# A change to a kernel

A Trainium2 kernel in Tile. Each change is traced through the code before it is run; then its result is given, and at the end why.

## The inputs

From the reference program:

~~~python
D_MODEL = 1024
BATCH = 1
SEQ = 2048
DEPTH = 1
DEC_BATCH = 8
DEC_SEQ = 1
PAST_LEN = 16384
PAGE_SIZE = 128
BRANCH_WIDTH = D_MODEL // 2
SSM_WIDTH = BRANCH_WIDTH
SSM_GROUP = 16
SSM_GROUPS = SSM_WIDTH // SSM_GROUP
SSM_STATE = 64
POOL_WIDTH = BRANCH_WIDTH
POOL_WINDOWS = (2, 4, 8, 16)
POOL_GROUPS = len(POOL_WINDOWS)
POOL_GROUP_WIDTH = POOL_WIDTH // POOL_GROUPS
POOL_HIST = max(POOL_WINDOWS) - 1
N_MEM = 256
MEM_HEADS = 4
MEM_HEAD_DIM = BRANCH_WIDTH // MEM_HEADS
MEM_WIDTH = MEM_HEADS * MEM_HEAD_DIM
N_BRANCH = 3
IN_WIDTH = SSM_WIDTH + POOL_WIDTH + MEM_WIDTH + N_BRANCH * D_MODEL
D_FF = -(-(8 * D_MODEL) // (3 * 256)) * 256
RMS_EPS = 1e-6
DT_MIN = 1e-3
DT_MAX = 1e-1
kernel_name = "hybrid_s5_pool_memxattn_step"
~~~

The reference program's inputs, by name, type and shape:

~~~text
x_prompt: float32 [1, 2048, 1024]
x_sample: float32 [8, 1, 1024]
mem_prompt: float32 [1, 256, 1024]
cache_mem_k: float32 [1, 8, 256, 4, 128]
cache_mem_v: float32 [1, 8, 256, 4, 128]
state_ssm_re: float32 [1, 8, 32, 64]
state_ssm_im: float32 [1, 8, 32, 64]
state_pool: float32 [1, 8, 15, 512]
g_mix_pre: float32 [1, 1024]
g_mix_post: float32 [1, 1024]
g_ffn_pre: float32 [1, 1024]
g_ffn_post: float32 [1, 1024]
g_mem: float32 [1, 1024]
w_in: float32 [1, 1024, 4608]
w_kv: float32 [1, 1024, 1024]
ssm_lam_re: float32 [1, 32, 64]
ssm_lam_im: float32 [1, 32, 64]
ssm_log_dt: float32 [1, 32]
ssm_b_re: float32 [1, 32, 64, 16]
ssm_b_im: float32 [1, 32, 64, 16]
ssm_c_re: float32 [1, 32, 16, 64]
ssm_c_im: float32 [1, 32, 16, 64]
ssm_d: float32 [1, 512]
ssm_w_glu: float32 [1, 512, 512]
ssm_b_glu: float32 [1, 512]
pool_w: float32 [1, 4, 128, 128]
pool_scale: float32 [1, 512]
w_branch_up: float32 [1, 3, 512, 1024]
w_out: float32 [1, 1024, 1024]
w_ffn_in: float32 [1, 1024, 5632]
w_ffn_out: float32 [1, 2816, 1024]
~~~

## The kernel

This version passes the check below. Parts that the changes do not touch are left out, as marked.

~~~python
import math
from contextlib import ExitStack
import numpy as np
import concourse.bass as bass
import concourse.bacc as bacc
import concourse.tile as tile
from concourse import mybir
from concourse.bass_utils import run_bass_kernel_spmd
from concourse.masks import make_identity
F32 = mybir.dt.float32
F32R = mybir.dt.float32r
I32 = mybir.dt.int32
AF = mybir.ActivationFunctionType
ALU = mybir.AluOpType
AX = mybir.AxisListType.X
MUL, ADD, SUB = ALU.mult, ALU.add, ALU.subtract
P = 128
SEQ = 2048
DM = 1024
KD = DM // P
TQ = 512
NQ = SEQ // TQ
NCK = TQ // 4
NS = 8
QS = 1
BW = 512
NB = BW // P
DFF = 2816
NF = DFF // P
FCH = (6, 6, 5, 5)
FOFF = (0, 6, 12, 17)
NMEM = 256
NH = 4
W520 = TQ + NS
EPS = 1e-6
SCALE = P ** -0.5
GELU_K = 2.0 * math.sqrt(2.0 / math.pi)
MAGIC = 1.5 * 2.0 ** 23
TC_ARGS = {"schedule_with_timeline_sim": True}
AHEAD = 4
STEPS = (2, 3, 1, 1)
ON_POOL = ("us", "gl", "uq", "wk", "wv")
ORDER = ((1, 2, 0), (0, 1, 2), (0, 1, 2), (0, 1, 2))
def _weight_plan():
    us = [("us", i) for i in range(4)]
    glu = [("gl", i) for i in range(2)]
    proj = [("uq", 0), ("uq", 1), ("KT",), ("V",), ("uq", 2), ("uq", 3)]
    proj += [("up", 3), ("up", 2), ("up", 1), ("pw",), ("up", 0)]
    def gates(b):
        r = []
        for j in range(KD):
            if j % 2 == 0:
                r.append(("ub", b, j // 2))
            r.append(("gt", b, j))
        return r
    wo = [("wo", m) for m in range(KD)]
    ffn = []
    for c in range(len(FCH)):
        for f in range(FOFF[c], FOFF[c] + FCH[c]):
            ffn += [("fa", f), ("fb", f)]
        if c > 0:
            ffn += [("fo", c - 1, m) for m in range(KD)]
    ffn += [("fo", len(FCH) - 1, m) for m in range(KD)]
    seq = [("wk", h) for h in range(NH)] + [("wv", i) for i in range(4)] + us
    for q in range(NQ):
        if q > 0:
            seq += glu
        seq += proj
        for b in ORDER[q]:
            if q == 0 and b == 0:
                seq += glu
            seq += gates(b)
        seq += wo
        if q + 1 < NQ:
            seq += us
        seq += ffn
    return seq
_SEQ = _weight_plan()
_STORED = [k for k in dict.fromkeys(_SEQ) if k[0] not in ("KT", "V")]
_WIDX = {k: i for i, k in enumerate(_STORED)}
def _ncols(key):
    if key[0] == "pw":
        return NB * P
    if key[0] == "fo":
        return FCH[key[1]] * P
    return KD * P
def trunk(ctx, tc, nc, I, O):
    V, S, G, T = nc.vector, nc.scalar, nc.gpsimd, nc.tensor
    pool = ctx.enter_context(tc.tile_pool(name="sb", bufs=1))
    psp = ctx.enter_context(tc.tile_pool(name="ps", bufs=1, space=bass.MemoryType.PSUM))
    drp = ctx.enter_context(tc.tile_pool(name="dr", bufs=1, space=bass.MemoryType.DRAM))
    uid = [0]
    BUFS = {"h": 16, "br": 24, "acc": 8, "xr": 3, "U": 7, "G": 2, "PT": 4, "tmp": 7, "rb": 1, "rb2": 1,
            "ops": 4, "wr": 2, "wh": 4, "wl": 4}
    SIZE = {"tmp": 528, "ops": 512, "G": 512, "wr": 1024, "wh": 1024, "wl": 1024}
    def nm(tag):
        uid[0] += 1
        return f"{tag}_{uid[0]}"
    def slot(tag, dt=F32):
        n = nm(tag)
        return pool.tile([P, SIZE.get(tag, W520)], dt, tag=tag, name=n, bufs=BUFS[tag])
    def small(shape, tag, bufs=1, dt=F32):
        n = nm(tag)
        return pool.tile(shape, dt, tag=tag, name=n, bufs=bufs)
    def psum():
        n = nm("pa")
        return psp.tile([P, 512], F32, tag="pa", name=n, bufs=6)
    def psum2():
        n = nm("pb")
        return psp.tile([P, 512], F32, tag="pb", name=n, bufs=2)
    def dram(shape, name):
        return drp.tile(shape, F32, tag=name, name=name, bufs=1)
    def f(ap):
        return ap.bitcast(F32)
    def split(dst_hi, dst_lo, src, eng=None):
        S.activation(dst_hi, src, AF.Copy)
        (eng or V).tensor_tensor(dst_lo, src, f(dst_hi), SUB)
    def blocks(q):
        return [(0, 256), (256, 264)] if q == QS else [(0, 512)]
    def width(q):
        return W520 if q == QS else TQ
    ident = small([P, P], "ident")
# ... lines 123 to 136 left out
    for c in carry:
        V.memset(c, 0.0)
    d_kt = dram([P, NH * NMEM], "d_kt")
    d_v = dram([P, 2 * BW], "d_v")
    d_ops = dram([4, 7, P, 512], "d_ops")
    d_x2 = dram([NQ, KD, P, W520], "d_x2")
    d_qs = dram([NH * NS, P], "d_qs")
    d_ps = dram([NH * NS, NMEM], "d_ps")
    d_rb = dram([NQ, P, W520], "d_rb")
    background = []
    def step(n=1):
        while n > 0 and background:
            try:
                next(background[0])
                n -= 1
            except StopIteration:
                background.pop(0)
    def flush():
        step(1 << 30)
    seq = _SEQ
    wstate = {"emit": 0, "cur": 0, "buf": {}}
# ... lines 158 to 171 left out
    def wget(*key):
        i = wstate["cur"]
        assert seq[i] == key, (seq[i], key)
        while wstate["emit"] <= min(i + AHEAD, len(seq) - 1):
            w_emit(wstate["emit"])
            wstate["emit"] += 1
        wstate["cur"] += 1
        return wstate["buf"].pop(i)
    def mm3(out, wh, wl, rh, rl, start, stop):
        T.matmul(out, lhsT=wh, rhs=rh, start=start, stop=False)
        T.matmul(out, lhsT=wh, rhs=rl, start=False, stop=False)
        T.matmul(out, lhsT=wl, rhs=rh, start=False, stop=stop)
    def mmk(q, ps, w, act, off=0, first=True, last=True):
        hi, lo = w
        nk = len(act)
        bl = blocks(q)
        for k in range(nk):
            sl = slice(off + k * P, off + (k + 1) * P)
            st, sp = first and k == 0, last and k == nk - 1
            ah, al = act[k]
            for p_, (o, n) in zip(ps, bl):
                T.matmul(p_[:, :n], lhsT=hi[:, sl], rhs=ah[:, o:o + n], start=st, stop=False)
                T.matmul(p_[:, :n], lhsT=hi[:, sl], rhs=al[:, o:o + n], start=False, stop=False)
            for p_, (o, n) in zip(ps, bl):
                T.matmul(p_[:, :n], lhsT=lo[:, sl], rhs=ah[:, o:o + n], start=False, stop=sp)
    def pst(q):
        return [psum() for _ in blocks(q)]
    def each(q, ps):
        return [(p_[:, :n], slice(o, o + n)) for p_, (o, n) in zip(ps, blocks(q))]
    def rsqrt_core(d, v, n):
        a = slot("tmp")[:, :n]
        V.tensor_scalar(d.bitcast(I32), v.bitcast(I32), -0.5, float(0x5F3759DF), MUL, ADD)
        V.tensor_scalar(v, v, -0.5, None, MUL)
        for _ in range(3):
            V.tensor_tensor(a, d, d, MUL)
            V.tensor_tensor(a, a, v, MUL)
            V.scalar_tensor_tensor(d, a, 1.5, d, ADD, MUL)
    def rsqrt_mean(dst, sums, bl):
        for o, n in bl:
            ps = psum2()
            T.matmul(ps[:, :n], lhsT=ones, rhs=sums[:, o:o + n], start=True, stop=True)
            v = slot("tmp")[:, :n]
            V.tensor_scalar(v, ps[:, :n], 1.0 / DM, EPS, MUL, ADD)
            rsqrt_core(dst[:, o:o + n], v, n)
    def rsqrt_scaled(dst, sums, r, bl):
        for o, n in bl:
            ps = psum2()
            T.matmul(ps[:, :n], lhsT=ones, rhs=sums[:, o:o + n], start=True, stop=True)
            v = slot("tmp")[:, :n]
            d = dst[:, o:o + n]
            rr = r[:, o:o + n]
            V.tensor_tensor(v, rr, ps[:, :n], MUL)
            V.tensor_tensor(v, v, rr, MUL)
            V.tensor_scalar(v, v, 1.0 / DM, EPS, MUL, ADD)
            rsqrt_core(d, v, n)
            V.tensor_tensor(d, d, rr, MUL)
    def load_x(q, k):
        t = slot("xr")
        nc.sync.dma_start(t[:, :TQ], I["x_t"][q, :, k, :])
        if q == QS:
            nc.sync.dma_start(t[:, TQ:], I["xs_t"][:, k, :])
        return t
    def diagonal(rb, nt):
        d = small([P, 4], "diag", 2)
        for i in range(nt):
            t = slot("tmp")[:, :P]
            V.tensor_tensor(t, rb[:, i * P:(i + 1) * P], ident, MUL)
            V.tensor_reduce(d[:, i:i + 1], t, AX, ADD)
        return d
    def norm_first(h):
        st = slot("tmp")
        for k in range(KD):
            xt = slot("br")[:, :TQ]
            nc.sync.dma_start(xt, I["x_t"][0, :, k, :])
            hi, lo = slot("h", F32R), slot("h", F32R)
            gk = g_pre[:, k:k + 1]
            S.activation(hi[:, :TQ], xt, AF.Copy, scale=gk)
            V.scalar_tensor_tensor(lo[:, :TQ], xt, gk, f(hi[:, :TQ]), MUL, SUB)
            h.append((hi, lo))
            sq = st if k == 0 else slot("tmp")
            S.activation(sq[:, :TQ], xt, AF.Square)
            if k > 0:
                G.tensor_tensor(st[:, :TQ], st[:, :TQ], sq[:, :TQ], ADD)
        rb = slot("rb2")
        rsqrt_mean(rb, st, [(0, TQ)])
        return rb
    def normed(q, ps):
        if q > 0:
            return each(q, ps)
        t = slot("tmp")
        V.tensor_tensor(t[:, :TQ], rb0[:, :TQ], ps[0], MUL)
        return [(t[:, :TQ], slice(0, TQ))]
    def norm_stats(q):
        n = width(q)
        st = slot("tmp")
# ... lines 267 to 276 left out
        rb = slot("rb")
# ... lines 278 to 280 left out
    def norm_apply(q, h):
        n = width(q)
        rb = slot("rb")
        nc.sync.dma_start(rb[:, :n], d_rb[q, :, :n])
        for k in range(KD):
            xt = load_x(q, k)
            t = slot("tmp")
            V.scalar_tensor_tensor(t[:, :n], xt[:, :n], g_pre[:, k:k + 1], rb[:, :n], MUL, MUL)
            hi, lo = slot("h", F32R), slot("h", F32R)
            split(hi[:, :n], lo[:, :n], t[:, :n])
            h.append((hi, lo))
            yield
    def mem_kv():
        mt = [slot("br") for _ in range(4)]
        for i in range(4):
            nc.sync.dma_start(mt[i][:, :512], I["mem_t"][:, i, :])
        st, sq = slot("tmp"), slot("tmp")
        S.activation(st[:, :512], mt[0][:, :512], AF.Square)
        for i in range(1, 4):
            sq = slot("tmp")
            S.activation(sq[:, :512], mt[i][:, :512], AF.Square)
            V.tensor_tensor(st[:, :512], st[:, :512], sq[:, :512], ADD)
        V.tensor_tensor(st[:, :256], st[:, :256], st[:, 256:512], ADD)
        mh, ml = [], []
        for i in range(4):
            hi, lo = slot("br", F32R), slot("br", F32R)
            for j in range(2):
                sl = slice(j * NMEM, (j + 1) * NMEM)
                gk = g_mem[:, 2 * i + j:2 * i + j + 1]
                S.activation(hi[:, sl], mt[i][:, sl], AF.Copy, scale=gk)
                V.scalar_tensor_tensor(lo[:, sl], mt[i][:, sl], gk, f(hi[:, sl]), MUL, SUB)
                mh.append(hi[:, sl])
                ml.append(lo[:, sl])
        rb = slot("rb")
        rsqrt_mean(rb, st, [(0, NMEM)])
        rv = diagonal(rb, 2)
        for hh in range(NH):
            wh, wl = wget("wk", hh)
            ps = psum()
            for k in range(KD):
                sl = slice(k * P, (k + 1) * P)
                mm3(ps[:, :NMEM], wh[:, sl], wl[:, sl], mh[k], ml[k], k == 0, k == KD - 1)
            t = slot("tmp")
            V.tensor_tensor(t[:, :NMEM], rb[:, :NMEM], ps[:, :NMEM], MUL)
            nc.sync.dma_start(d_kt[:, hh * NMEM:(hh + 1) * NMEM], t[:, :NMEM])
            nc.sync.dma_start(O["mk"][:, hh, :], t[:, :NMEM])
        pv = [psum() for _ in range(2)]
        for i in range(4):
            wh, wl = wget("wv", i)
            for kk in range(2):
                k = 2 * i + kk
                sl = slice(kk * BW, (kk + 1) * BW)
                for m in range(2):
                    ms = slice(m * P, (m + 1) * P)
                    T.matmul(pv[m], lhsT=mh[k][:, ms], rhs=wh[:, sl], start=k == 0, stop=False)
                    T.matmul(pv[m], lhsT=mh[k][:, ms], rhs=wl[:, sl], start=False, stop=False)
                    T.matmul(pv[m], lhsT=ml[k][:, ms], rhs=wh[:, sl], start=False, stop=k == KD - 1)
        for m in range(2):
            t = slot("tmp")
            S.activation(t[:, :BW], pv[m], AF.Copy, scale=rv[:, m:m + 1])
            nc.sync.dma_start(d_v[:, m * BW:(m + 1) * BW], t[:, :BW])
            nc.sync.dma_start(O["mv"][:, m, :], t[:, :BW])
    def exp_precise(dst, src, n):
        k, r, p = (slot("tmp")[:, :n] for _ in range(3))
        V.tensor_scalar(k, src, 1.0 / math.log(2.0), MAGIC, MUL, ADD)
        V.tensor_scalar(k, k, -MAGIC, None, ADD)
        V.tensor_scalar(k, k, -126.0, 127.0, ALU.max, ALU.min)
        V.scalar_tensor_tensor(r, k, -0.693359375, src, MUL, ADD)
        V.scalar_tensor_tensor(r, k, 2.12194440e-4, r, MUL, ADD)
        V.tensor_scalar(p, r, 1.0 / 5040.0, None, MUL)
        for c in (1.0 / 720, 1.0 / 120, 1.0 / 24, 1.0 / 6, 0.5, 1.0):
            V.scalar_tensor_tensor(p, p, c, r, ADD, MUL)
        V.tensor_scalar(k.bitcast(I32), k, float(2 ** 23), float(127 * 2 ** 23), MUL, ADD)
        V.scalar_tensor_tensor(dst, p, 1.0, k, ADD, MUL)
    def sincos(sn, cs, th, n):
        k, h2, p = (slot("tmp")[:, :n] for _ in range(3))
# ... lines 357 to 380 left out
    def s5_params():
        lam = small([P, 3, 16], "lam")
        nc.sync.dma_start(lam, I["lam"])
        lr, li, ld = (lam[:, i, :] for i in range(3))
        w = small([P, 12, 16], "s5w")
        dt_, mag, den, fr, fi, t0, t1, zr = (w[:, i, :] for i in range(8))
        exp_precise(dt_, ld, 16)
        th = slot("tmp")[:, :144].rearrange("p (a b) -> p a b", a=9)
        ex = small([P, 2, 16], "ex")
        V.tensor_tensor(ex[:, 0, :], lr, dt_, MUL)
        V.tensor_scalar(ex[:, 1, :], ex[:, 0, :], 4.0, None, MUL)
        V.tensor_tensor(th[:, 0, :], li, dt_, MUL)
        for m in range(1, 9):
            V.tensor_scalar(th[:, m, :], th[:, 0, :], float(2 ** m), None, MUL)
        mg = small([P, 2, 16], "mg")
        exp_precise(mg.rearrange("p a b -> p (a b)"), ex.rearrange("p a b -> p (a b)"), 32)
        V.tensor_copy(r4, mg[:, 1, :])
        sn, cs = small([P, 9, 16], "sn"), small([P, 9, 16], "cs")
        fl = "p a b -> p (a b)"
        sincos(sn.rearrange(fl), cs.rearrange(fl), th.rearrange(fl), 144)
        ap = small([P, 4, 2, 16], "apow")
        for k in range(4):
            apow[k + 1] = (ap[:, k, 0, :], ap[:, k, 1, :])
        ar, ai = apow[1]
        V.tensor_tensor(ar, mg[:, 0, :], cs[:, 0, :], MUL)
        V.tensor_tensor(ai, mg[:, 0, :], sn[:, 0, :], MUL)
        def cmul(o, x, y):
            V.tensor_tensor(t0, x[0], y[0], MUL)
            V.tensor_tensor(t1, x[1], y[1], MUL)
            V.tensor_tensor(o[0], t0, t1, SUB)
            V.tensor_tensor(t0, x[0], y[1], MUL)
            V.tensor_tensor(t1, x[1], y[0], MUL)
            V.tensor_tensor(o[1], t0, t1, ADD)
        cmul(apow[2], apow[1], apow[1])
        cmul(apow[3], apow[2], apow[1])
        cmul(apow[4], apow[2], apow[2])
        V.tensor_tensor(t0, lr, lr, MUL)
        V.tensor_tensor(t1, li, li, MUL)
        V.tensor_tensor(den, t0, t1, ADD)
        V.reciprocal(den, den)
        am1 = zr
        V.tensor_scalar(am1, ar, -1.0, None, ADD)
        V.tensor_tensor(t0, am1, lr, MUL)
        V.tensor_tensor(t1, ai, li, MUL)
        V.tensor_tensor(fr, t0, t1, ADD)
        V.tensor_tensor(fr, fr, den, MUL)
        V.tensor_tensor(t0, ai, lr, MUL)
        V.tensor_tensor(t1, am1, li, MUL)
        V.tensor_tensor(fi, t0, t1, SUB)
        V.tensor_tensor(fi, fi, den, MUL)
        return fr, fi, sn, cs
    def s5_operators(pre):
        fr, fi, sn, cs = pre
        dpp = small([P, 16], "dpp")
        nc.sync.dma_start(dpp, I["d_pp"])
        eye = small([P, 16], "eye")
        nc.sync.dma_start(eye, I["eye16"])
        def bc(a, g):
            return a[:, 4 * g:4 * g + 4].unsqueeze(2).to_broadcast([P, 4, 16])
        for g in range(4):
            yield
            bt = slot("tmp")
            nc.sync.dma_start(bt[:, :256], I["bc_s5"][:, g, :])
            pr = bt[:, :256].rearrange("p (w r c) -> p w r c", w=4, r=4)
            br_, bi_, cr_, ci_ = (pr[:, i] for i in range(4))
            wk = slot("tmp")
            wv = wk[:, :512].rearrange("p (w r c) -> p w r c", w=8, r=4)
            t0, t1, bbr, bbi = (wv[:, i] for i in range(4))
            V.tensor_tensor(t0, br_, bc(fr, g), MUL)
            V.tensor_tensor(t1, bi_, bc(fi, g), MUL)
            V.tensor_tensor(bbr, t0, t1, SUB)
            V.tensor_tensor(t0, bi_, bc(fr, g), MUL)
            V.tensor_tensor(t1, br_, bc(fi, g), MUL)
            V.tensor_tensor(bbi, t0, t1, ADD)
            Bc = [slot("tmp"), slot("tmp")]
# ... lines 456 to 460 left out
                V.tensor_tensor(t0, bbr, bc(a_r, g), MUL)
                V.tensor_tensor(t1, bbi, bc(a_i, g), MUL)
                V.tensor_tensor(Bv[0][:, :, 3 - k, :], t0, t1, SUB)
                V.tensor_tensor(t0, bbi, bc(a_r, g), MUL)
                V.tensor_tensor(t1, bbr, bc(a_i, g), MUL)
                V.tensor_tensor(Bv[1][:, :, 3 - k, :], t0, t1, ADD)
            yield
            BD = [slot("br"), slot("br")]
            for c in range(2):
                bd = BD[c][:, :512].rearrange("p (r h s c) -> p r h (s c)", r=4, h=2, s=4)
                V.memset(BD[c][:, :512], 0.0)
                bsrc = Bc[c][:, :256].rearrange("p (r x) -> p r x", r=4)
                for h in range(2):
                    sl = slice(64 * h, 64 * h + 64)
                    S.activation(bd[sl, :, h, :], bsrc[sl], AF.Copy)
                ps = psum2()
                for i in range(4):
                    T.transpose(ps[:, i * P:(i + 1) * P], BD[c][:, i * P:(i + 1) * P], ident)
                ev = slot("br")
                S.activation(ev[:, :512], ps, AF.Copy)
                nc.sync.dma_start(d_ops[g, c], ev[:, :512])
            V.tensor_scalar(t1, ci_, -1.0, None, MUL)
            ps = psum2()
            for i in range(4):
                o = ps[:, i * 16:(i + 1) * 16]
                T.matmul(o, lhsT=BD[0][:, i * P:(i + 1) * P], rhs=cr_[:, i, :], start=True, stop=False)
                T.matmul(o, lhsT=BD[1][:, i * P:(i + 1) * P], rhs=t1[:, i, :], start=False, stop=True)
            kt = slot("tmp")
            ktv = kt[:, :64].rearrange("p (r c) -> p r c", r=4)
            dg = kt[:, 64:128].rearrange("p (r c) -> p r c", r=4)
            V.tensor_tensor(dg, dpp[:, 4 * g:4 * g + 4].unsqueeze(2).to_broadcast([P, 4, 16]),
                            eye.unsqueeze(1).to_broadcast([P, 4, 16]), MUL)
            V.tensor_tensor(ktv, dg, ps[:, :64].rearrange("p (r c) -> p r c", r=4), ADD)
            tp = slot("br")
            V.memset(tp[:, :512], 0.0)
            tpv = tp[:, :512].rearrange("p (r t h c) -> p r h t c", r=4, h=2, t=4)
            for h in range(2):
                for t in range(4):
                    n = 16 * (t + 1)
                    src = 64 * h + 16 * (3 - t)
                    nc.sync.dma_start(tpv[64 * h:64 * h + n, :, h, t, :], ktv[src:src + n])
            nc.sync.dma_start(d_ops[g, 2], tp[:, :512])
            yield
            Wc = [slot("tmp"), slot("tmp")]
            Wv = [t[:, :256].rearrange("p (r s c) -> p r s c", r=4, s=4) for t in Wc]
            for t in range(4):
                a_r, a_i = apow[t + 1]
                V.tensor_tensor(t0, cr_, bc(a_r, g), MUL)
                V.tensor_tensor(t1, ci_, bc(a_i, g), MUL)
                V.tensor_tensor(Wv[0][:, :, t, :], t0, t1, SUB)
                V.tensor_tensor(t0, cr_, bc(a_i, g), MUL)
                V.tensor_tensor(t1, ci_, bc(a_r, g), MUL)
                V.tensor_tensor(t0, t0, t1, ADD)
                V.tensor_scalar(Wv[1][:, :, t, :], t0, -1.0, None, MUL)
            for c in range(2):
                wd = slot("br")
                V.memset(wd[:, :512], 0.0)
                wdv = wd[:, :512].rearrange("p (r t h c) -> p r h t c", r=4, h=2, t=4)
                wsrc = Wc[c][:, :256].rearrange("p (r t c) -> p r t c", r=4, t=4)
                for h in range(2):
                    sl = slice(64 * h, 64 * h + 64)
                    S.activation(wdv[sl, :, h], wsrc[sl], AF.Copy)
                nc.sync.dma_start(d_ops[g, 3 + c], wd[:, :512])
            yield
            tc_, ts_ = slot("br"), slot("br")
            u0 = slot("tmp")
            u1 = slot("tmp")
            C3 = tc_[:, :512].rearrange("p (r n) -> p r n", r=4)
            S3 = ts_[:, :512].rearrange("p (r n) -> p r n", r=4)
            sl4 = slice(4 * g, 4 * g + 4)
            V.tensor_copy(C3[:, :, 0], cs[:, 2, sl4])
            V.tensor_copy(S3[:, :, 0], sn[:, 2, sl4])
# ... lines 533 to 541 left out
                G.tensor_tensor(C3[:, :, n:2 * n], a0, a1, SUB)
                G.tensor_tensor(a0, sl_, cb, MUL)
                G.tensor_tensor(a1, cl, sb_, MUL)
                G.tensor_tensor(S3[:, :, n:2 * n], a0, a1, ADD)
            nc.sync.dma_start(d_ops[g, 5], tc_[:, :512])
            nc.sync.dma_start(d_ops[g, 6], ts_[:, :512])
            yield "done"
    def ssm_project(q, h):
        ps = [psum() for _ in range(4)]
        pss = psum2() if q == QS else None
        for i in range(4):
            wh, wl = wget("us", i)
            for kk in range(2):
                k = 2 * i + kk
                sl = slice(kk * BW, (kk + 1) * BW)
                hi, lo = h[k]
                st, sp = k == 0, k == KD - 1
                outs = [(ps[s], slice(s * P, (s + 1) * P)) for s in range(4)]
                if pss is not None:
                    outs.append((pss[:NS, :], slice(TQ, W520)))
                for o, cs_ in outs:
                    T.matmul(o, lhsT=hi[:, cs_], rhs=wh[:, sl], start=st, stop=False)
                    T.matmul(o, lhsT=hi[:, cs_], rhs=wl[:, sl], start=False, stop=False)
                    T.matmul(o, lhsT=lo[:, cs_], rhs=wh[:, sl], start=False, stop=sp)
        U = [slot("U") for _ in range(4)]
        rs = diagonal(rb0, 4) if q == 0 else None
        for s in range(4):
            for g in range(4):
                dst = U[g][:, :512].rearrange("p (x s c) -> p x s c", x=8, s=4)[:, :, s, :]
                src = ps[s][:, g * P:(g + 1) * P].rearrange("p (x c) -> p x c", x=8)
                S.activation(dst, src, AF.Copy, scale=1.0 if rs is None else rs[:, s:s + 1])
        us = None
        if pss is not None:
            us = slot("U")[:NS, :BW]
            S.activation(us, pss[:NS, :], AF.Copy)
        return U, us
    def s5_group(q, g, U, us, out):
        def op(i):
            t = slot("ops")
            nc.sync.dma_start(t, d_ops[g, i])
            return t
# ... lines 583 to 601 left out
        t0, t1 = slot("tmp")[:, :512], slot("tmp")[:, :512]
# ... lines 603 to 617 left out
        t0, t1 = slot("tmp")[:, :512], slot("tmp")[:, :512]
# ... lines 619 to 621 left out
        V.tensor_tensor(t3, gi, Cs, MUL)
        yield
        v3 = lambda a: a.rearrange("p (r n) -> p r n", r=4)
        gs = slice(4 * g, 4 * g + 4)
        for dst, a, b, o, cy in ((gr, t0, t1, SUB, carry[0]), (gi, t2, t3, ADD, carry[1])):
            V.tensor_copy(v3(dst)[:, :, 0], cy[:, gs])
            V.tensor_tensor(v3(dst)[:, :, 1:P], v3(a)[:, :, 0:P - 1], v3(b)[:, :, 0:P - 1], o)
            V.tensor_tensor(cy[:, gs], v3(a)[:, :, P - 1], v3(b)[:, :, P - 1], o)
        Tp, Wre, Wim = op(2), op(3), op(4)
        py = psum2()
        pyv = py.rearrange("p (t r x) -> p r t x", t=4, r=4)
        t3d = lambda a: a.rearrange("p (t x) -> p t x", t=4)
        for i in range(4):
            sl = slice(i * P, (i + 1) * P)
            T.matmul(pyv[:, i], lhsT=Ut[:, sl], rhs=t3d(Tp[:, sl]), start=True, stop=False)
            T.matmul(pyv[:, i], lhsT=gr[:, sl], rhs=t3d(Wre[:, sl]), start=False, stop=False)
            T.matmul(pyv[:, i], lhsT=gi[:, sl], rhs=t3d(Wim[:, sl]), start=False, stop=True)
        yield
        y = slot("tmp")[:, :512]
        gelu(y, py)
        if q == QS:
            ysT = sample_out(g, samp, Tp, Wre, Wim)
        yield
        pt = psum2()
        for t in range(4):
            T.transpose(pt[:, t * P:(t + 1) * P], y[:, t * P:(t + 1) * P], ident)
        yT = slot("U")
        S.activation(yT[:, :TQ], pt, AF.Copy)
        if q == QS:
            V.tensor_copy(yT[:, TQ:W520], ysT)
        out.append(yT)
        yield
    def s5(q, U, us, out):
        for g in range(4):
            yield from s5_group(q, g, U[g], us, out)
    def gelu(dst, src):
        S.activation(dst, src, AF.Square)
        V.tensor_scalar(dst, dst, 0.044715, 1.0, MUL, ADD)
        V.tensor_tensor(dst, dst, src, MUL)
        S.activation(dst, dst, AF.Sigmoid, scale=GELU_K)
        V.tensor_tensor(dst, dst, src, MUL)
# ... lines 663 to 675 left out
        h0 = small([P, 2, 4, NS], "h0", 1)
# ... lines 677 to 697 left out
    def sample_out(g, samp, Tp, Wre, Wim):
        ut, h0 = samp
        py = psum2()
# ... lines 701 to 712 left out
        return ysT
    def glu(q, yT):
        n = width(q)
        act = []
# ... lines 717 to 735 left out
    def pool_project(q, m, h):
        n = width(q)
        w = wget("up", m)
        ps = pst(q)
        mmk(q, ps, w, h)
        pbt = slot("tmp")
        pb = pbt[:, :528].rearrange("p (s c) -> p s c", s=4)
        for p_, (o, nn) in zip(ps, blocks(q)):
            ns = min(nn, TQ) // P
            s0 = o // P
            src = p_[:, :ns * P].rearrange("p (s c) -> p s c", c=P)
            if q == 0:
                V.tensor_tensor(pb[:, :, 4:132], rb0[:, :TQ].rearrange("p (s c) -> p s c", c=P), src, MUL)
            else:
                S.activation(pb[:, s0:s0 + ns, 4:132], src, AF.Copy)
        V.tensor_copy(pb[:, :, 0:4], hist[:, m])
        V.tensor_copy(hist[:, m], pb[:, :, 128:132])
        win = 2 << m
        A = slot("tmp")[:, :528].rearrange("p (s c) -> p s c", s=4)
        G.tensor_tensor(A[:, 1:4, 0:132], pb[:, 1:4, 0:132], pb[:, 0:3, 0:132], ADD)
        G.tensor_tensor(A[:, 0, 1:132], pb[:, 0, 1:132], pb[:, 3, 0:131], ADD)
        if m >= 1:
            B = slot("tmp")[:, :528].rearrange("p (s c) -> p s c", s=4)
            G.tensor_tensor(B[:, 2:4, 1:132], A[:, 2:4, 1:132], A[:, 0:2, 1:132], ADD)
            G.tensor_tensor(B[:, 0:2, 1:132], A[:, 0:2, 1:132], A[:, 2:4, 0:131], ADD)
            A = B
        if m >= 2:
            B = slot("tmp")[:, :528].rearrange("p (s c) -> p s c", s=4)
            G.tensor_tensor(B[:, :, 2:132], A[:, :, 2:132], A[:, :, 1:131], ADD)
            A = B
        if m >= 3:
            B = slot("tmp")[:, :528].rearrange("p (s c) -> p s c", s=4)
            G.tensor_tensor(B[:, :, 4:132], A[:, :, 4:132], A[:, :, 2:130], ADD)
            A = B
        if q == 0:
            V.tensor_tensor(A[:, :, 4:8], A[:, :, 4:8], ptab[:, m], MUL)
        pd = slot("tmp")
        V.scalar_tensor_tensor(pd[:, :TQ].rearrange("p (s c) -> p s c", s=4), A[:, :, 4:132], 1.0 / win,
                               pb[:, :, 4:132], MUL, SUB)
        if q == QS:
            hs = small([P, NS, 16], "hs", 1)
            nc.sync.dma_start(hs[:, :, 0:15], I["sp_t"][:, m])
            V.tensor_copy(hs[:, :, 15], ps[-1][:, 256:264])
            nc.sync.dma_start(O["sp"][:, m], hs[:, :, 1:16])
            sm = small([P, NS], "sm", 2)
            V.tensor_reduce(sm, hs[:, :, 16 - win:16], AX, ADD)
            V.scalar_tensor_tensor(pd[:, TQ:W520], sm, 1.0 / win, hs[:, :, 15], MUL, SUB)
        hi, lo = slot("br", F32R), slot("br", F32R)
        split(hi[:, :n], lo[:, :n], pd[:, :n])
        return hi, lo
    def pool_mix(q, m, pd, w):
        ps = pst(q)
        mmk(q, ps, w, [pd], off=m * P)
        hi, lo = slot("br", F32R), slot("br", F32R)
        sc = pscale[:, m:m + 1]
        for p_, sl in each(q, ps):
            S.activation(hi[:, sl], p_, AF.Copy, scale=sc)
            V.scalar_tensor_tensor(lo[:, sl], p_, sc, f(hi[:, sl]), MUL, SUB)
        return hi, lo
    def q_project(q, m, h, qs):
        w = wget("uq", m)
        ps = pst(q)
        mmk(q, ps, w, h)
        hi, lo = slot("br", F32R), slot("br", F32R)
        for p_, sl in normed(q, ps):
            e = min(sl.stop, TQ)
            nn = e - sl.start
            S.activation(hi[:, sl.start:e], p_[:, :nn], AF.Copy)
            V.tensor_tensor(lo[:, sl.start:e], p_[:, :nn], f(hi[:, sl.start:e]), SUB)
        if q == QS:
            V.tensor_copy(qs[:, m, :], ps[-1][:, 256:264])
        return hi, lo
    def scores(q, m, qt, KT):
        hi, lo = qt
        ks = slice(m * NMEM, (m + 1) * NMEM)
        es = []
        for half in range(2):
# ... lines 813 to 823 left out
            for j in range(2):
                sl = slice(j * NMEM, (j + 1) * NMEM)
                S.activation(e[:, sl], ps[:, sl], AF.Exp, bias=mx[:, j:j + 1], scale=SCALE, accum_out=mx[:, 2 + j:3 + j])
            V.reciprocal(mx[:, 4:6], mx[:, 2:4])
            for j in range(2):
                sl = slice(j * NMEM, (j + 1) * NMEM)
                S.activation(e[:, sl], e[:, sl], AF.Copy, scale=mx[:, 4 + j:5 + j])
            es.append(e)
        return es
    def attend(q, m, es, Vw):
        pp = [psum2() for _ in range(2)]
        for half in range(2):
            for j in range(2):
                s = 2 * half + j
                for mt in range(2):
                    T.transpose(pp[mt][:, s * P:(s + 1) * P],
                                es[half][:, j * NMEM + mt * P:j * NMEM + (mt + 1) * P], ident)
        pT = [slot("PT", F32R) for _ in range(4)]
        for mt in range(2):
            split(pT[2 * mt][:, :TQ], pT[2 * mt + 1][:, :TQ], pp[mt])
        po = psum()
        for mt in range(2):
            vs = slice(mt * BW + m * P, mt * BW + (m + 1) * P)
            mm3(po, Vw[0][:, vs], Vw[1][:, vs], pT[2 * mt][:, :TQ], pT[2 * mt + 1][:, :TQ], mt == 0, mt == 1)
        oh, ol = slot("br", F32R), slot("br", F32R)
        split(oh[:, :TQ], ol[:, :TQ], po)
        return oh, ol
    def sample_attention(qs, o_mem):
        pt = psum2()
        T.transpose(pt[:NH * NS, :P], qs.rearrange("p h b -> p (h b)"), ident)
        qrow = small([NH * NS, P], "qrow")
        S.activation(qrow, pt[:NH * NS, :P], AF.Copy)
# ... lines 856 to 868 left out
        pp = psum2()
        for mt in range(2):
# ... lines 871 to 882 left out
        for b in range(NS):
            for hp in range(2):
# ... lines 885 to 890 left out
                V.tensor_reduce(os_[:, b, 2 * hp:2 * hp + 2], vc[:, :512].rearrange("p (h m) -> p h m", h=2), AX, ADD)
                yield
        for m in range(NH):
            hi, lo = o_mem[m]
            split(hi[:, TQ:W520], lo[:, TQ:W520], os_[:, :, m])
        yield
    def projections(q, h, br):
        qs = small([P, NH, NS], "qs") if q == QS else None
        o_mem, pd, es, qt = [], {}, {}, []
        ns = 2 if q == 0 else 0
        qt.append(q_project(q, 0, h, qs))
        step(ns)
        qt.append(q_project(q, 1, h, qs))
        KT = wget("KT")
        es[0] = scores(q, 0, qt[0], KT)
        Vw = wget("V")
        step(ns)
        qt.append(q_project(q, 2, h, qs))
        o_mem.append(attend(q, 0, es[0], Vw))
        es[1] = scores(q, 1, qt[1], KT)
        step(ns)
        qt.append(q_project(q, 3, h, qs))
        if q == QS:
            background.append(sample_attention(qs, o_mem))
            step(2)
        o_mem.append(attend(q, 1, es[1], Vw))
        es[2] = scores(q, 2, qt[2], KT)
        step(ns)
        pd[3] = pool_project(q, 3, h)
        o_mem.append(attend(q, 2, es[2], Vw))
        es[3] = scores(q, 3, qt[3], KT)
        step(ns)
        pd[2] = pool_project(q, 2, h)
        o_mem.append(attend(q, 3, es[3], Vw))
        step(ns)
        pd[1] = pool_project(q, 1, h)
        step(ns)
        w = wget("pw")
        pd[0] = pool_project(q, 0, h)
        step(ns)
        o_pool = {}
        for m in (3, 2, 1, 0):
            o_pool[m] = pool_mix(q, m, pd[m], w)
        br[1] = [o_pool[m] for m in range(NB)]
        br[2] = o_mem
    def gates(q, b, first, last, h, ob, acc, out):
        n = width(q)
        wub = None
        for j in range(KD):
            if j % 2 == 0:
                wub = wget("ub", b, j // 2)
            wg = wget("gt", b, j)
            pg = pst(q)
            mmk(q, pg, wg, h)
            pu = pst(q)
            mmk(q, pu, wub, ob, off=(j % 2) * NB * P)
            step(STEPS[q])
            if first:
                acc.append(slot("acc"))
            t = acc[j] if first else slot("tmp")
            for (g_, sl), (u_, _) in zip(normed(q, pg), each(q, pu)):
                S.activation(t[:, sl], g_, AF.Sigmoid)
                V.tensor_tensor(t[:, sl], t[:, sl], u_, MUL)
            if not first:
                (V if last else G).tensor_tensor(acc[j][:, :n], acc[j][:, :n], t[:, :n], ADD)
            if last:
                hi, lo = slot("br", F32R), slot("br", F32R)
                split(hi[:, :n], lo[:, :n], acc[j][:, :n])
                out.append((hi, lo))
    def out_project(q, mg):
        n = width(q)
        z, st = [], slot("tmp")
        for m in range(KD):
            w = wget("wo", m)
            ps = pst(q)
            mmk(q, ps, w, mg)
            zt = slot("acc")
            sq = st if m == 0 else slot("tmp")
            for p_, sl in each(q, ps):
                S.activation(sq[:, sl], p_, AF.Square)
                S.activation(zt[:, sl], p_, AF.Copy, scale=g_post[:, m:m + 1])
            if m > 0:
                V.tensor_tensor(st[:, :n], st[:, :n], sq[:, :n], ADD)
            z.append(zt)
            step()
        return z, st
    def residual(q, z, st):
        n = width(q)
        rb = slot("rb")
        rsqrt_mean(rb, st, blocks(q))
        st2 = slot("tmp")
        h2 = []
        for k in range(KD):
            xt = load_x(q, k)
            zk = z[k][:, :n]
            V.tensor_tensor(zk, zk, rb[:, :n], MUL)
            G.tensor_tensor(zk, zk, xt[:, :n], ADD)
            nc.sync.dma_start(d_x2[q, k, :, :n], zk)
            hi, lo = slot("h", F32R), slot("h", F32R)
            gk = g_fpre[:, k:k + 1]
            S.activation(hi[:, :n], zk, AF.Copy, scale=gk)
            V.scalar_tensor_tensor(lo[:, :n], zk, gk, f(hi[:, :n]), MUL, SUB)
            h2.append((hi, lo))
            sq = st2 if k == 0 else slot("tmp")
            S.activation(sq[:, :n], zk, AF.Square)
            if k > 0:
                V.tensor_tensor(st2[:, :n], st2[:, :n], sq[:, :n], ADD)
        rb2 = slot("rb2")
        rsqrt_mean(rb2, st2, blocks(q))
        return h2, rb2
    def ffn_in(q, c, h2, rb2):
        n = width(q)
        out = []
        for fi in range(FOFF[c], FOFF[c] + FCH[c]):
            wa = wget("fa", fi)
            pa = pst(q)
            mmk(q, pa, wa, h2)
            wb = wget("fb", fi)
            pb = pst(q)
            mmk(q, pb, wb, h2)
            t, sg = slot("tmp"), slot("tmp")
            for a_, sl in each(q, pa):
                V.tensor_tensor(t[:, sl], rb2[:, sl], a_, MUL)
            S.activation(sg[:, :n], t[:, :n], AF.Sigmoid)
            G.tensor_tensor(t[:, :n], t[:, :n], sg[:, :n], MUL)
            for b_, sl in each(q, pb):
                V.tensor_tensor(t[:, sl], t[:, sl], b_, MUL)
            hi, lo = slot("br", F32R), slot("br", F32R)
            split(hi[:, :n], lo[:, :n], t[:, :n])
            out.append((hi, lo))
            step()
        return out
    def ffn_out(q, c, ft, z, last):
        n = width(q)
        st = slot("tmp") if last else None
        for m in range(KD):
            w = wget("fo", c, m)
            ps = pst(q)
            mmk(q, ps, w, ft)
            if c == 0:
                z.append(slot("acc"))
            for p_, sl in each(q, ps):
                if c == 0:
                    S.activation(z[m][:, sl], p_, AF.Copy)
                else:
                    V.tensor_tensor(z[m][:, sl], z[m][:, sl], p_, ADD)
            if last:
                sq = st if m == 0 else slot("tmp")
                S.activation(sq[:, :n], z[m][:, :n], AF.Square)
                if m > 0:
                    V.tensor_tensor(st[:, :n], st[:, :n], sq[:, :n], ADD)
            if m % 2:
                step()
        return st
    def finish(q, z, st, rb2):
        n = width(q)
        rb = slot("rb")
        rsqrt_scaled(rb, st, rb2, blocks(q))
        yield
        for k in range(KD):
# ... lines 1051 to 1056 left out
            if q == QS:
                nc.sync.dma_start(O["ys_t"][:, k, :], z[k][:, TQ:W520])
            yield
    def run(*gens):
        for gen in gens:
            for _ in gen:
                pass
    def s5_first(U, yT):
        pre = s5_params()
        yield
        ops = s5_operators(pre)
        for g in range(4):
            for mark in ops:
                yield
                if mark == "done":
                    break
            yield from s5_group(0, g, U[g], None, yT)
    h = []
    mem_kv()
    rb0 = norm_first(h)
    yT = []
    U, us = ssm_project(0, h)
    background.append(s5_first(U, yT))
    for q in range(NQ):
        br = [None] * 3
        if q > 0:
            br[0] = glu(q, yT)
            step(1)
        projections(q, h, br)
        acc, mg = [], []
        for i, b in enumerate(ORDER[q]):
# ... lines 1088 to 1090 left out
            if b == 2 and q == QS:
                flush()
            if i == 1 and q + 1 < NQ:
                background.append(norm_stats(q + 1))
            gates(q, b, i == 0, i == 2, h, br[b], acc, mg)
        flush()
        h = []
        if q + 1 < NQ:
            background.append(norm_apply(q + 1, h))
        z, st = out_project(q, mg)
        flush()
        h2, rb2 = residual(q, z, st)
        if q + 1 < NQ:
            U, us = ssm_project(q + 1, h)
            yT = []
            background.append(s5(q + 1, U, us, yT))
        z = []
        prev = ffn_in(q, 0, h2, rb2)
        for c in range(1, len(FCH)):
            cur = ffn_in(q, c, h2, rb2)
            ffn_out(q, c - 1, prev, z, False)
            prev = cur
        flush()
        if q + 1 < NQ:
            h = []
            background.append(norm_apply(q + 1, h))
        st = ffn_out(q, len(FCH) - 1, prev, z, True)
        flush()
        background.append(finish(q, z, st, rb2))
# ... lines 1120 to 1123 left out
_OUTS = {
# ... lines 1125 to 1127 left out
def _pack(a):
# ... lines 1129 to 1131 left out
    def kt(w):
        k = w.shape[0] // P
        return w.reshape(k, P, -1).transpose(1, 0, 2).reshape(P, -1)
# ... lines 1135 to 1189 left out
    d["eye16"] = c(np.tile(np.eye(16, dtype=np.float32), (8, 1)))
# ... lines 1191 to 1196 left out
def kernel(**inputs):
    arrays = _pack({k: np.asarray(v) for k, v in inputs.items()})
    nc = bacc.Bacc("TRN2", target_bir_lowering=False, num_devices=1)
    I = {k: nc.dram_tensor("in_" + k, v.shape, F32, kind="ExternalInput").ap() for k, v in arrays.items()}
    O = {k: nc.dram_tensor("out_" + k, s, F32, kind="ExternalOutput").ap() for k, s in _OUTS.items()}
# ... lines 1202 to 1208 left out
    pp = o["pp"].transpose(3, 2, 1, 0).reshape(16, BW)[1:].reshape(1, 1, 15, BW)
    mk = o["mk"].transpose(2, 1, 0).reshape(1, 1, NMEM, NH, P)
    mv = o["mv"].reshape(P, 2, NH, P).transpose(1, 0, 2, 3).reshape(1, 1, NMEM, NH, P)
    hs = [o["hs"][:, i].reshape(2, 64, 16, NS).transpose(3, 2, 0, 1).reshape(1, NS, 32, 64) for i in range(2)]
# ... lines 1213 to 1215 left out
~~~

## The check

Each version is built for the chip and then run in the instruction-level simulator with its race detector on. The run must end, and the outputs must be finite and agree with the reference within bounds. A version can fail by a data race, a semaphore race, a deadlock, NaN or inf, wrong values, a read of memory that it has not written, or a refusal by the build. The simulator fills memory that was never written with NaN and refuses most reads of bytes that still belong to an earlier tile. Tile gives a tile its slot at its first write; tiles of one tag take their slots in the order in which the code first writes them, while other ready work may be reordered; a deadlock over slots is found when the kernel is built. The race detector takes semaphore waits and drains, with what follows from them, as order. Queue order serves between TensorE's matmuls and transposes, except in the row-tile case below; on another engine it does not order a compute instruction's write after an earlier compute instruction's read, whatever the distance. It also counts as data races, when nothing orders them, two engines on one PSUM bank and 32-partition quadrant, reads included; two matmuls from different row tiles of one tiling mode into one bank and quadrant; and two Pool instructions in which different Q7 cores both read or both write the same 16 partitions, the cores being counted from each operand's start partition. A wait on an engine's compute instruction covers its earlier compute instructions. Most reads of SBUF or PSUM bytes last written under another tensor's name are refused, padding included.

## Change 1, to the kernel above

~~~diff
--- before.py
+++ after.py
@@ -38,7 +38,7 @@
 MAGIC = 1.5 * 2.0 ** 23
 TC_ARGS = {"schedule_with_timeline_sim": True}
 AHEAD = 4
-STEPS = (2, 3, 1, 1)
+STEPS = (1, 3, 1, 1)
 ON_POOL = ("us", "gl", "uq", "wk", "wv")
 ORDER = ((1, 2, 0), (0, 1, 2), (0, 1, 2), (0, 1, 2))
 def _weight_plan():
@@ -84,8 +84,27 @@
     if key[0] == "fo":
         return FCH[key[1]] * P
     return KD * P
+class Tensor:
+    def __init__(self, tc, nc):
+        self.tc, self.nc = tc, nc
+        self.last = None
+        self.pinned = 0
+    def _done(self, r):
+        if self.pinned == 0:
+            self.last = r.ins.name
+        elif self.last is not None:
+            self.tc.add_manual_dep(r.ins, self.last, mybir.DependencyInfo(
+                mybir.DependencyClass.NoSync, mybir.DependencyReason.DATA), reason="order")
+    def matmul(self, *a, **k):
+        self._done(self.nc.tensor.matmul(*a, **k))
+    def transpose(self, *a, **k):
+        self._done(self.nc.tensor.transpose(*a, **k))
+    def __enter__(self):
+        self.pinned += 1
+    def __exit__(self, *a):
+        self.pinned -= 1
 def trunk(ctx, tc, nc, I, O):
-    V, S, G, T = nc.vector, nc.scalar, nc.gpsimd, nc.tensor
+    V, S, G, T = nc.vector, nc.scalar, nc.gpsimd, Tensor(tc, nc)
     pool = ctx.enter_context(tc.tile_pool(name="sb", bufs=1))
     psp = ctx.enter_context(tc.tile_pool(name="ps", bufs=1, space=bass.MemoryType.PSUM))
     drp = ctx.enter_context(tc.tile_pool(name="dr", bufs=1, space=bass.MemoryType.DRAM))
@@ -147,7 +166,8 @@
     def step(n=1):
         while n > 0 and background:
             try:
-                next(background[0])
+                with T:
+                    next(background[0])
                 n -= 1
             except StopIteration:
                 background.pop(0)
@@ -251,7 +271,7 @@
             sq = st if k == 0 else slot("tmp")
             S.activation(sq[:, :TQ], xt, AF.Square)
             if k > 0:
-                G.tensor_tensor(st[:, :TQ], st[:, :TQ], sq[:, :TQ], ADD)
+                V.tensor_tensor(st[:, :TQ], st[:, :TQ], sq[:, :TQ], ADD)
         rb = slot("rb2")
         rsqrt_mean(rb, st, [(0, TQ)])
         return rb
@@ -437,13 +457,13 @@
         nc.sync.dma_start(eye, I["eye16"])
         def bc(a, g):
             return a[:, 4 * g:4 * g + 4].unsqueeze(2).to_broadcast([P, 4, 16])
-        for g in range(4):
-            yield
-            bt = slot("tmp")
+        held = {}
+        def inputs(g):
+            bt = slot("br")
             nc.sync.dma_start(bt[:, :256], I["bc_s5"][:, g, :])
             pr = bt[:, :256].rearrange("p (w r c) -> p w r c", w=4, r=4)
             br_, bi_, cr_, ci_ = (pr[:, i] for i in range(4))
-            wk = slot("tmp")
+            wk = slot("br")
             wv = wk[:, :512].rearrange("p (w r c) -> p w r c", w=8, r=4)
             t0, t1, bbr, bbi = (wv[:, i] for i in range(4))
             V.tensor_tensor(t0, br_, bc(fr, g), MUL)
@@ -464,7 +484,6 @@
                 V.tensor_tensor(t0, bbi, bc(a_r, g), MUL)
                 V.tensor_tensor(t1, bbr, bc(a_i, g), MUL)
                 V.tensor_tensor(Bv[1][:, :, 3 - k, :], t0, t1, ADD)
-            yield
             BD = [slot("br"), slot("br")]
             for c in range(2):
                 bd = BD[c][:, :512].rearrange("p (r h s c) -> p r h (s c)", r=4, h=2, s=4)
@@ -473,18 +492,23 @@
                 for h in range(2):
                     sl = slice(64 * h, 64 * h + 64)
                     S.activation(bd[sl, :, h, :], bsrc[sl], AF.Copy)
+            nci = wv[:, 4]
+            V.tensor_scalar(nci, ci_, -1.0, None, MUL)
+            return BD, cr_, ci_, nci, wv
+        def bmat(g):
+            BD, cr_, ci_, nci, wv = held[g]
+            for c in range(2):
                 ps = psum2()
                 for i in range(4):
                     T.transpose(ps[:, i * P:(i + 1) * P], BD[c][:, i * P:(i + 1) * P], ident)
                 ev = slot("br")
                 S.activation(ev[:, :512], ps, AF.Copy)
                 nc.sync.dma_start(d_ops[g, c], ev[:, :512])
-            V.tensor_scalar(t1, ci_, -1.0, None, MUL)
             ps = psum2()
             for i in range(4):
                 o = ps[:, i * 16:(i + 1) * 16]
                 T.matmul(o, lhsT=BD[0][:, i * P:(i + 1) * P], rhs=cr_[:, i, :], start=True, stop=False)
-                T.matmul(o, lhsT=BD[1][:, i * P:(i + 1) * P], rhs=t1[:, i, :], start=False, stop=True)
+                T.matmul(o, lhsT=BD[1][:, i * P:(i + 1) * P], rhs=nci[:, i, :], start=False, stop=True)
             kt = slot("tmp")
             ktv = kt[:, :64].rearrange("p (r c) -> p r c", r=4)
             dg = kt[:, 64:128].rearrange("p (r c) -> p r c", r=4)
@@ -500,7 +524,9 @@
                     src = 64 * h + 16 * (3 - t)
                     nc.sync.dma_start(tpv[64 * h:64 * h + n, :, h, t, :], ktv[src:src + n])
             nc.sync.dma_start(d_ops[g, 2], tp[:, :512])
-            yield
+        def wmat(g):
+            _, cr_, ci_, nci, wv = held[g]
+            t0, t1 = wv[:, 5], wv[:, 6]
             Wc = [slot("tmp"), slot("tmp")]
             Wv = [t[:, :256].rearrange("p (r s c) -> p r s c", r=4, s=4) for t in Wc]
             for t in range(4):
@@ -521,7 +547,7 @@
                     sl = slice(64 * h, 64 * h + 64)
                     S.activation(wdv[sl, :, h], wsrc[sl], AF.Copy)
                 nc.sync.dma_start(d_ops[g, 3 + c], wd[:, :512])
-            yield
+        def table(g):
             tc_, ts_ = slot("br"), slot("br")
             u0 = slot("tmp")
             u1 = slot("tmp")
@@ -545,7 +571,22 @@
                 G.tensor_tensor(S3[:, :, n:2 * n], a0, a1, ADD)
             nc.sync.dma_start(d_ops[g, 5], tc_[:, :512])
             nc.sync.dma_start(d_ops[g, 6], ts_[:, :512])
+        held[0] = inputs(0)
+        yield
+        wmat(0)
+        yield
+        table(0)
+        for g in range(4):
+            yield
+            if g < 3:
+                held[g + 1] = inputs(g + 1)
+            yield
+            bmat(g)
             yield "done"
+            if g < 3:
+                wmat(g + 1)
+                yield
+                table(g + 1)
     def ssm_project(q, h):
         ps = [psum() for _ in range(4)]
         pss = psum2() if q == QS else None
@@ -628,6 +669,7 @@
             V.tensor_tensor(v3(dst)[:, :, 1:P], v3(a)[:, :, 0:P - 1], v3(b)[:, :, 0:P - 1], o)
             V.tensor_tensor(cy[:, gs], v3(a)[:, :, P - 1], v3(b)[:, :, P - 1], o)
         Tp, Wre, Wim = op(2), op(3), op(4)
+        yield
         py = psum2()
         pyv = py.rearrange("p (t r x) -> p r t x", t=4, r=4)
         t3d = lambda a: a.rearrange("p (t x) -> p t x", t=4)
@@ -636,7 +678,6 @@
             T.matmul(pyv[:, i], lhsT=Ut[:, sl], rhs=t3d(Tp[:, sl]), start=True, stop=False)
             T.matmul(pyv[:, i], lhsT=gr[:, sl], rhs=t3d(Wre[:, sl]), start=False, stop=False)
             T.matmul(pyv[:, i], lhsT=gi[:, sl], rhs=t3d(Wim[:, sl]), start=False, stop=True)
-        yield
         y = slot("tmp")[:, :512]
         gelu(y, py)
         if q == QS:
@@ -832,19 +873,21 @@
         return es
     def attend(q, m, es, Vw):
         pp = [psum2() for _ in range(2)]
-        for half in range(2):
-            for j in range(2):
-                s = 2 * half + j
-                for mt in range(2):
-                    T.transpose(pp[mt][:, s * P:(s + 1) * P],
-                                es[half][:, j * NMEM + mt * P:j * NMEM + (mt + 1) * P], ident)
+        with T:
+            for half in range(2):
+                for j in range(2):
+                    s = 2 * half + j
+                    for mt in range(2):
+                        T.transpose(pp[mt][:, s * P:(s + 1) * P],
+                                    es[half][:, j * NMEM + mt * P:j * NMEM + (mt + 1) * P], ident)
         pT = [slot("PT", F32R) for _ in range(4)]
         for mt in range(2):
             split(pT[2 * mt][:, :TQ], pT[2 * mt + 1][:, :TQ], pp[mt])
         po = psum()
-        for mt in range(2):
-            vs = slice(mt * BW + m * P, mt * BW + (m + 1) * P)
-            mm3(po, Vw[0][:, vs], Vw[1][:, vs], pT[2 * mt][:, :TQ], pT[2 * mt + 1][:, :TQ], mt == 0, mt == 1)
+        with T:
+            for mt in range(2):
+                vs = slice(mt * BW + m * P, mt * BW + (m + 1) * P)
+                mm3(po, Vw[0][:, vs], Vw[1][:, vs], pT[2 * mt][:, :TQ], pT[2 * mt + 1][:, :TQ], mt == 0, mt == 1)
         oh, ol = slot("br", F32R), slot("br", F32R)
         split(oh[:, :TQ], ol[:, :TQ], po)
         return oh, ol
@@ -897,7 +940,7 @@
     def projections(q, h, br):
         qs = small([P, NH, NS], "qs") if q == QS else None
         o_mem, pd, es, qt = [], {}, {}, []
-        ns = 2 if q == 0 else 0
+        ns = 1 if q == 0 else 0
         qt.append(q_project(q, 0, h, qs))
         step(ns)
         qt.append(q_project(q, 1, h, qs))
@@ -929,8 +972,9 @@
         pd[0] = pool_project(q, 0, h)
         step(ns)
         o_pool = {}
-        for m in (3, 2, 1, 0):
-            o_pool[m] = pool_mix(q, m, pd[m], w)
+        with T:
+            for m in (3, 2, 1, 0):
+                o_pool[m] = pool_mix(q, m, pd[m], w)
         br[1] = [o_pool[m] for m in range(NB)]
         br[2] = o_mem
     def gates(q, b, first, last, h, ob, acc, out):
@@ -942,6 +986,7 @@
             wg = wget("gt", b, j)
             pg = pst(q)
             mmk(q, pg, wg, h)
+            step(STEPS[q])
             pu = pst(q)
             mmk(q, pu, wub, ob, off=(j % 2) * NB * P)
             step(STEPS[q])
@@ -977,7 +1022,8 @@
     def residual(q, z, st):
         n = width(q)
         rb = slot("rb")
-        rsqrt_mean(rb, st, blocks(q))
+        with T:
+            rsqrt_mean(rb, st, blocks(q))
         st2 = slot("tmp")
         h2 = []
         for k in range(KD):
@@ -995,10 +1041,8 @@
             S.activation(sq[:, :n], zk, AF.Square)
             if k > 0:
                 V.tensor_tensor(st2[:, :n], st2[:, :n], sq[:, :n], ADD)
-        rb2 = slot("rb2")
-        rsqrt_mean(rb2, st2, blocks(q))
-        return h2, rb2
-    def ffn_in(q, c, h2, rb2):
+        return h2, st2
+    def ffn_in(q, c, h2, rb2, st2=None):
         n = width(q)
         out = []
         for fi in range(FOFF[c], FOFF[c] + FCH[c]):
@@ -1008,6 +1052,9 @@
             wb = wget("fb", fi)
             pb = pst(q)
             mmk(q, pb, wb, h2)
+            if st2 is not None and fi == 0:
+                with T:
+                    rsqrt_mean(rb2, st2, blocks(q))
             t, sg = slot("tmp"), slot("tmp")
             for a_, sl in each(q, pa):
                 V.tensor_tensor(t[:, sl], rb2[:, sl], a_, MUL)
@@ -1065,12 +1112,16 @@
         pre = s5_params()
         yield
         ops = s5_operators(pre)
+        done = 0
         for g in range(4):
-            for mark in ops:
+            grp = s5_group(0, g, U[g], None, yT)
+            while done <= g:
+                done += next(ops, None) == "done"
                 yield
-                if mark == "done":
-                    break
-            yield from s5_group(0, g, U[g], None, yT)
+            for _ in grp:
+                if done < 4:
+                    done += next(ops, None) == "done"
+                yield
     h = []
     mem_kv()
     rb0 = norm_first(h)
@@ -1099,13 +1150,14 @@
             background.append(norm_apply(q + 1, h))
         z, st = out_project(q, mg)
         flush()
-        h2, rb2 = residual(q, z, st)
+        h2, st2 = residual(q, z, st)
+        rb2 = slot("rb2")
         if q + 1 < NQ:
             U, us = ssm_project(q + 1, h)
             yT = []
             background.append(s5(q + 1, U, us, yT))
         z = []
-        prev = ffn_in(q, 0, h2, rb2)
+        prev = ffn_in(q, 0, h2, rb2, st2)
         for c in range(1, len(FCH)):
             cur = ffn_in(q, c, h2, rb2)
             ffn_out(q, c - 1, prev, z, False)
~~~

### Trace

1. The hunks in diff order:
- `STEPS` for q 0 goes from 2 to 1.
- A new class `Tensor` wraps matmul and transpose. `step` pins under `with T`.
- `norm_first` sums `st` on VectorE instead of GpSimd.
- `s5_operators` is cut into `inputs`, `bmat`, `wmat`, `table`. `bt` and `wk` move from tag "tmp" (7) to tag "br" (24). `nci` is `wv[:, 4]`; the scratch in `wmat` is `wv[:, 5]` and `wv[:, 6]`.
- One `yield` in `s5_group` moves ahead of the `py` matmuls.
- `attend`, `pool_mix` and `rsqrt_mean` are pinned.
- `ns` is 1 for q 0. `gates` gains a second `step(STEPS[q])`.
- `rb2` is filled inside `ffn_in`.
- `s5_first` interleaves `ops` with a group's sections.

2. `Tensor`: with `pinned == 0` it records `self.last = r.ins.name`. Pinned instructions get a NoSync edge to that recorded instruction. Can an edge point forward? `self.last` is always an instruction already traced, so every edge points backward in code order and closes no cycle by itself. Calls pass `*a, **k` through unchanged, and every visible `T.` use is `matmul` or `transpose`.

3. `norm_first`: `V.tensor_tensor(st, st, sq, ADD)` has two SBUF inputs, fp32, all on 128 partitions from partition 0. It is legal on VectorE, and `st` is first written by the k = 0 Square.

4. `wk` views: 512 columns as `w=8, r=4` give 8 blocks of 64. Blocks 0 to 3 are t0, t1, bbr, bbi; block 4 is written by `V.tensor_scalar(nci, ci_, ...)` in `inputs` before `bmat` reads it. Blocks 5 and 6 are written in `wmat` before they are read. Names match, so no unwritten read arises here.

5. Do the DRAM operators exist before `s5_group` loads them? `bmat(g)` traces stores 0, 1, 2; `wmat(g)` 3, 4; `table(g)` 5, 6. `while done <= g` keeps group g back until its "done", which follows all three. The code order is right.

6. `rb2` order: `rb2 = slot("rb2")` is only a name until `rsqrt_mean(rb2, st2, ...)` at fi == 0, ahead of `V.tensor_tensor(t[:, sl], rb2[:, sl], a_, MUL)`. With q 1, `pst` takes 2 banks for each of pa and pb, 4 of 6; `rsqrt_mean` uses tag "pb". `st2` holds one "tmp" slot longer, across `ssm_project`. `ssm_project` allocates no "tmp" at q > 0, and `step` only runs after the fi = 0 body, so this closes.

7. The background trips for q 0. `projections` calls `step(1)` after qt0, V, es1, es2, es3, attend 3, pd1 and pd0: eight steps. By hand:
- step 1: `s5_params`
- step 2: `inputs(0)`
- step 3: `wmat(0)`
- step 4: `table(0)`
- step 5: `inputs(1)`
- step 6: `bmat(0)`, done = 1
- step 7: group 0 first section, `wmat(1)`
- step 8: next section, `table(1)`
Group 0 has at least four yields in the printed lines. Omitted ones would change nothing here, since `ops` advances once per step either way.

8. Live "br" tiles during those steps. Each held group keeps 4: `bt`, `wk`, `BD[0]`, `BD[1]`. At step 6: o_mem 8, pd[3] and pd[2] 4, held[0] and held[1] 8, plus one `ev` or `tp`: 21. At step 8: pd 8, o_mem 8, held[1] 4, `tc_` and `ts_` 2: 22. In `pool_mix` at m = 3: 8 + 8 + 4 + 2 = 22. All are within 24.

9. Next comes `gates` with b = 1 (`ORDER[0]` is 1, 2, 0). `ob` is o_pool, 4 pairs = 8 tiles, read by `mmk(q, pu, wub, ob, ...)` at each j up to 7. o_mem, 8 tiles, waits for b = 2. That is 16 live through j = 0.
- Step 9, between pg and pu of j = 0: `inputs(2)`. held[1] 4 + held[2] 4 + 16 = 24. It just fits.
- Step 10, after pu of j = 0: `bmat(1)` writes `ev = slot("br")`: the 25th tile.

10. Can one of the 24 be released without `ev`? The readers of held[1] that remain are the matmuls with `lhsT=BD[0]`, `rhs=cr_`, `lhsT=BD[1]`, `rhs=nci`, so all four tiles are needed there. They write a third `psum2()`, and tag "pb" has `bufs=2`. The c = 0 `ps` is released only by `S.activation(ev[:, :512], ps, AF.Copy)`, which needs the slot; the c = 1 `ps` likewise. The third cannot get a bank, so held[1] stays. held[2] is read by `bmat(2)`, whose "pb" tiles come later still.

11. Could reordered gate work finish b = 1 first and free o_pool? It needs pu of j = 7. Each j evacuates pg through `normed`, which at q 0 first writes `t = slot("tmp")`. The steps inside j = 1 put `wmat(2)` and `table(2)` ahead of that tile in the "tmp" order. `table(2)` takes `tc_, ts_` from "br", which come after the blocked `ev`, and u0, u1 from "tmp"; lines 533 to 541 are left out, so what first writes u0 is not seen.

12. Step 11 does not rest wholly on u0. Once group 0 ends, group 1 starts, loading `d_ops[1, i]`; entries 0 to 2 are stored by the blocked `bmat(1)`, and entries 5 and 6 come from `table(1)`. Its `py = psum2()` and `pt = psum2()` queue behind the blocked "pb" tile, so `y = slot("tmp")` is not written and later "tmp" tiles wait behind it. Group 0's own late `pt`, if traced after step 10, is behind it also. With two steps per j, group 1's `y` falls well before j = 7. The `t` of later j then waits, "pa" has 6 banks at 2 per j, and pu of j = 7 is never reached. `wmat(2)` also keeps two `Wc` tiles in "tmp" because its `wd` needs "br". The ring closes: `ev` waits for "br", "br" waits for readers that wait for `ev` or for "tmp" and "pb" behind it.

13. o_mem is read in `gates` b = 2, after b = 1, with its own "tmp" tiles later in the order, so it offers no way out. The omitted head of `s5_group` can only add "br" tiles.

14. Remaining places: the moved `yield` keeps `Tp`, `Wre`, `Wim` across one step. Tag "ops" has 4, and no other code uses it, so it closes. Values and races show no fault in the printed lines.

15. Weighing: the only fault found is the "br" count of 25 against 24 at `bmat(1)` inside `gates` b = 1. It follows from fixed step counts, and no reordering found breaks the ring. The forecast is a deadlock over slots, found when the kernel is built, before any value is computed.

Verdict before the run: it deadlocks (chance of passing: 7 in 100).

### Result

The version deadlocked.

~~~text
DeadlockException: Deadlock detected!
Tile xr_612_3185 (needed by I-3186, InstDMACopy from kernel.py::250) is waiting for a slot of tag 'xr' of pool 'sb' (bufs=3); all of that tag's slots are held by xr_606_3156, xr_607_3160, xr_610_3179.
Tile h0_1062_5430 (needed by I-5431, InstDMACopy from kernel.py::718) is waiting for a slot of tag 'h0' of pool 'sb' (bufs=1); all of that tag's slots are held by h0_941_4771.
Tile hs_1645_8508 (needed by I-8509, InstDMACopy from kernel.py::818) is waiting for a slot of tag 'hs' of pool 'sb' (bufs=1); all of that tag's slots are held by hs_1616_8365.
Tile pb_382_1864 (needed by I-1865, InstMatmult from kernel.py::99) is waiting for a slot of tag 'pb' of pool 'ps' (bufs=2); all of that tag's slots are held by pb_378_1848, pb_380_1856.
Tile br_379_1853 (needed by I-1854, InstActivation from kernel.py::505) is waiting for a slot of tag 'br' of pool 'sb' (bufs=24); all of that tag's slots are held by br_208_991, br_209_992, br_234_1129, br_235_1130, br_265_1292, br_266_1293, br_273_1328, br_274_1330, br_277_1359, br_278_1360, br_297_1443, br_298_1444, br_349_1714, br_350_1715, br_352_1722, br_353_1723, br_355_1730, br_356_1731, br_358_1738, br_359_1739, br_367_1787, br_368_1789, br_371_1818, br_372_1819.
Tile pa_465_2397 (needed by I-2398, InstMatmult from kernel.py::99) is waiting for a slot of tag 'pa' of pool 'ps' (bufs=6); all of that tag's slots are held by pa_390_1898, pa_398_1975, pa_413_2074, pa_422_2146, pa_439_2220, pa_452_2309.
Tile wr_483_2499 (needed by I-2500, InstDMACopy from kernel.py::188) is waiting for a slot of tag 'wr' of pool 'sb' (bufs=2); all of that tag's slots are held by wr_459_2385, wr_462_2391.
Tile wh_460_2387 (needed by I-2389, InstActivation from kernel.py::135) is waiting for a slot of tag 'wh' of pool 'sb' (bufs=4); all of that tag's slots are held by wh_388_1894, wh_408_2064, wh_411_2070, wh_437_2216.
[cut]
~~~

## Trying a fix

Steps 9 and 10 found it. br_379 is the `ev` of `bmat(1)`; the 24 holders are `o_mem` (8), `o_pool` (8), held[1] (br_273, 274, 277, 278) and held[2] (br_367, 368, 371, 372). The repair keeps one held set, so `inputs(g + 1)` follows `bmat(g)`.

~~~diff
--- before.py
+++ after.py
@@ -579,10 +579,9 @@
         for g in range(4):
             yield
-            if g < 3:
-                held[g + 1] = inputs(g + 1)
-            yield
             bmat(g)
             yield "done"
             if g < 3:
+                held[g + 1] = inputs(g + 1)
+                yield
                 wmat(g + 1)
                 yield
~~~

During `gates` b = 1 the count becomes 16 plus one held set of 4, plus at most 2 short-lived tiles: 22 of 24. The peak in `pool_mix` stays 22. Each operator set is still stored before its group's "done", and `inputs` still runs three steps ahead of its `bmat`. Group 0 starts one step earlier, so its "tmp" tiles can meet `pool_project`: likely 4 plus 3 of 7. Left-out lines of `s5_group` remain the main risk. Chance of passing: 72 in 100.

The patched version passed the check.

The run confirms that the patched version builds and passes the check; it was not run on a chip. The patch cures the fault by cutting live tiles and adds no order edge. It gives up preparing the next group's inputs before the current `bmat`: `inputs` now leads its own `bmat` by three sections, where `inputs(0)` led by four and the later ones by five. The forecast's "at most 2 short-lived tiles" is one short: `bmat` writes three "br" tiles, two `ev` and `tp`, which can be live together, so the count can reach 23, still within 24. The "tmp" count of 4 plus 3 was guessed over left-out lines, and the pass does not prove it. The printed code shows no second place to mend.

## Why change 1 failed

The rule, from the check: first writes of one tag keep code order, so a tile whose slot must come from a holder that waits behind that tile can never be written. Other ready work may be reordered, but it cannot overtake the blocked tile within its tag.

The original kernel kept `bt` and `wk` in "tmp" and finished each group before preparing the next, so "br" never carried two groups' inputs on top of the foreground's tiles.

On a chip. The build stops while the instructions are being ordered, so no program exists and nothing reaches a chip.

The trace in hindsight. The forecast was right, and steps 9 and 10 decided it. The eight calls of `step(ns)` and the trips through `inputs(2)` and `bmat(1)` recount correctly. The patched version moves `inputs(g + 1)` behind `bmat(g)`, which also brings each `bmat` one step forward, and it passes, which bears out the "br" count. Step 8's "plus one `ev` or `tp`" counts too few: `bmat(0)` writes two `ev` and one `tp`, so step 6 of the background can hold 23 tiles, not 21. Its conclusion, within 24, still holds.

Step 14's "no other code uses it", of tag "ops", rests on left-out lines, as does step 13's claim that the omitted head "can only add" tiles. Steps 11 and 12 argue a ring through "tmp"; the printed part of the message names no "tmp" tile, so that link stays open, while the full "pa" tag supports the stalled gates.

To carry over. When a change holds one group's inputs across the next group's work, or moves tiles to another tag, add up that tag's live tiles at each interleaved step, including those of the foreground code. Then check whether the next tile of the tag is needed before any holder can be released.
